# A change to a kernel

A Trainium2 kernel in raw Bass. Each change is traced through the code before it is run; then its result is given, and at the end why.

## The inputs

From the reference program:

~~~python
D_MODEL = 1024
BATCH = 1
SEQ = 1024
DEPTH = 2
CHUNK = 64
HEAD_DIM = 64
MIX_WIDTH = D_MODEL
H_A = 4
BAND_A = 9
REL_CLIP = 128
H_B = 4
KV_B = 2
WINDOW_B = 128
BAND_B = WINDOW_B // CHUNK
H_C = 4
DQK_C = HEAD_DIM // 2
DV_C = HEAD_DIM
H_D = 4
H_IDX = 4
D_IDX = 32
TOPK_MAX = 256
Q_BLOCK = 128
D_FF = 4 * D_MODEL
ROPE_THETA = 10000.0
LN_EPS = 1e-5
DEEPNORM_ALPHA = (2 * DEPTH) ** 0.25
DEEPNORM_BETA = (8 * DEPTH) ** -0.25
IN_SIZES = (
    H_A * HEAD_DIM, H_A * HEAD_DIM, H_A * HEAD_DIM,
    H_B * HEAD_DIM, KV_B * HEAD_DIM, KV_B * HEAD_DIM,
    H_C * 2 * DQK_C, H_C * 2 * DQK_C, H_C * DV_C,
    H_D * HEAD_DIM, HEAD_DIM, HEAD_DIM,
    H_IDX * D_IDX, D_IDX, H_IDX,
)
P_IN = sum(IN_SIZES)
kernel_name = "hybrid_chunk_causal_headgroups"
_drawn_inputs = setup_inputs
def setup_inputs(seed: int = 0) -> dict:
    key = jax.random.key(seed)
    ks = jax.random.split(key, 11)
    f32 = jnp.float32
    return {
        "x": jax.random.normal(ks[0], (BATCH, SEQ, D_MODEL), f32),
        "w_in": jax.random.normal(ks[1], (DEPTH, D_MODEL, P_IN), f32) * D_MODEL ** -0.5,
        "rel_bias": jax.random.normal(ks[2], (DEPTH, H_A, 2 * REL_CLIP + 1), f32) * 0.1,
        "sinks": jax.random.normal(ks[3], (DEPTH, H_B), f32) * 0.5,
        "diff_lambda": jax.random.normal(ks[4], (DEPTH, 4, DQK_C), f32) * 0.1,
        "diff_subln_g": 1.0 + 0.02 * jax.random.normal(ks[5], (DEPTH, DV_C), f32),
        "w_out": jax.random.normal(ks[6], (DEPTH, MIX_WIDTH, D_MODEL), f32) * (MIX_WIDTH ** -0.5 * DEEPNORM_BETA),
        "ln_g": 1.0 + 0.02 * jax.random.normal(ks[7], (DEPTH, 2, D_MODEL), f32),
        "ln_b": 0.02 * jax.random.normal(ks[8], (DEPTH, 2, D_MODEL), f32),
        "w_up": jax.random.normal(ks[9], (DEPTH, D_MODEL, D_FF), f32) * D_MODEL ** -0.5,
        "w_down": jax.random.normal(ks[10], (DEPTH, D_FF, D_MODEL), f32) * (D_FF ** -0.5 * DEEPNORM_BETA),
    }
def setup_inputs(seed=0):
    import zlib
    import numpy as np
    out = dict(_drawn_inputs(seed))
    spreads = {}
    factors = {'rel_bias': 32.944, 'sinks': 8.0, 'diff_lambda': 6.775, 'diff_subln_g': 8.0}
    for name, (base, spread) in spreads.items():
        noise = np.random.default_rng([zlib.crc32(name.encode()), seed]).standard_normal(out[name].shape)
        drawn = base * np.exp(spread * noise) if base else spread * noise
        out[name] = __import__('jax').numpy.asarray(drawn.astype(out[name].dtype))
    for name, factor in factors.items():
        out[name] = (out[name] * factor).astype(out[name].dtype)
    return out
~~~

## The kernel

This version passes the check below. Parts that the changes do not touch are left out, as marked.

~~~python
from contextlib import ExitStack
import numpy as np
import concourse.bass as bass
from concourse import mybir
F32 = mybir.dt.float32
F32R = mybir.dt.float32r
BF16 = mybir.dt.bfloat16
I32 = mybir.dt.int32
U8 = mybir.dt.uint8
ALU = mybir.AluOpType
ACT = mybir.ActivationFunctionType
AX_X = mybir.AxisListType.X
D_MODEL, SEQ, DEPTH, CHUNK, HD = 1024, 1024, 2, 64, 64
P = 128
TILES = SEQ // P
KT = D_MODEL // P
H = 4
# ... lines 18 to 20 left out
H_IDX, D_IDX = 4, 32
DQK_C = 32
LN_EPS = 1e-5
ALPHA = (2 * DEPTH) ** 0.25
BIG = 1e30
W = 512
BLK = 256
A_Q, A_K, A_V = 0, 256, 512
B_Q, B_K, B_V = 768, 1024, 1152
C_Q, C_K, C_V = 1280, 1536, 1792
D_Q, D_K, D_V = 2048, 2304, 2368
I_Q, P_IN = 2432, 2596
N_ABC, N_D, N_I = D_Q, I_Q - D_Q, P_IN - I_Q
GROUPS = [(I_Q, P_IN), (D_Q, I_Q)] + [(W * j, W * j + W) for j in (2, 3, 1, 0)]
RING = 4
# ... lines 36 to 39 left out
B_W = 2 * P
FF_CHUNKS = D_FF // W
FIRST_SEL = TOPK // P
SEL = list(range(FIRST_SEL, TILES))
SEL_N = [P * (i + 1) for i in SEL]
SEL_AT = [sum(SEL_N[:j]) for j in range(len(SEL))]
NSEL = len(SEL)
BY_DVE, BY_ACT = [4, 3, 1], [5, 2, 0]
COL = {j: c for c, j in enumerate(BY_DVE + BY_ACT)}
# ... lines 49 to 96 left out
RELEASE = _plan_releases()
HEADS = [(kind, h) for kind in "CABD" for h in range(H)]
DV = HD
JOBS = [(hd, m) for hd in range(len(HEADS)) for m in range(2 if HEADS[hd][0] == "C" else 1)]
C_JOBS = 2 * H
SCALE = {"A": HD ** -0.5, "B": HD ** -0.5, "C": DQK_C ** -0.5, "D": HD ** -0.5}
SLOT = [0, 1, 0, 1] + [2, 0, 1] * 4
# ... lines 104 to 118 left out
    for job, (hd, _) in enumerate(JOBS):
        kind = HEADS[hd][0]
# ... lines 121 to 125 left out
STEPS = list(_steps())
N_STEPS = len(STEPS)
FIRST_STEP = [min(n for n, z in enumerate(STEPS) if z[0] == j) for j in range(len(JOBS))] + [N_STEPS]
HALF_END = [n for n, z in enumerate(STEPS) if z[6]]
HALF_OF = {n: m for m, n in enumerate(HALF_END)}
LAG, TURN_LAG = 2, 5
LAST_STEPS = TURN_LAG + 1
def first_key(kind, i):
    return {"A": max(0, i - BAND_T + 1), "B": max(0, i - 1)}.get(kind, 0)
def pieces(job):
    kind = HEADS[JOBS[job][0]][0]
    for i in range(TILES):
# ... lines 138 to 141 left out
        if cut <= i:
            yield i, 1 if k0 < cut else 0, cut, i + 1
PIECES = [list(pieces(j)) for j in range(len(JOBS))]
PIECE_BASE = [sum(len(z) for z in PIECES[:j]) for j in range(len(JOBS) + 1)]
def at_step(n):
    if n >= N_STEPS:
# ... lines 148 to 177 stand in the diff
        S = {n: ctx.enter_context(nc.semaphore(n)) for n in sem_names}
        w_loaded = [ctx.enter_context(nc.semaphore(f"w_loaded{j}")) for j in range(RAW_RING)]
        stacked = [ctx.enter_context(nc.semaphore(f"stacked{j}")) for j in range(3)]
        const_loaded = ctx.enter_context(nc.semaphore("const_loaded"))
# ... lines 182 to 187 left out
        def tensor(name, shape, dtype, offset=None):
            size = int(np.prod(shape[1:])) * mybir.dt.size(dtype)
            return nc.alloc_sbuf_tensor_at(name, [P] + list(shape[1:]), dtype,
                                           offset=region(size) if offset is None else offset)
# ... lines 192 to 195 left out
        raw_i = tensor("raw_i", [P, TILES, N_I], F32, X0 + score_bytes)
        compared = tensor("compared", [P, 2, SEQ], U8)
        R1 = region(8 * D_MODEL * TILES)
        xhi = tensor("xhi", [P, KT, SEQ], F32R, R1)
# ... lines 200 to 207 stand in the diff
        r += 8 * H * P + 6 * P
        oe = [tensor(f"oe{j}", [P, W], F32, r + 4 * W * j) for j in range(2)]
        r += 8 * W
        mT = tensor("mT", [P, P], F32R, r)
# ... lines 212 to 216 left out
        R2 = region(4 * TILES * (N_ABC + N_D + 11))
        row = [BLK, BLK, V_ROW, BLK, BLK + 2, BLK, BLK, V_ROW]
        place = [R2 + 4 * TILES * sum(row[:b]) for b in range(9)]
        raw01 = tensor("raw01", [P, 2, TILES, BLK], F32, R2)
        raw = [raw01[:, 0], raw01[:, 1]] + [tensor(f"raw{b}", [P, TILES, row[b]], F32, place[b]) for b in range(2, 8)]
        v_a, v_c = (raw[b][:].rearrange("p t (h d) -> p t h d", d=HD + 1) for b in (2, 7))
# ... lines 223 to 228 stand in the diff
        ik = tensor("ik", [P, SEQ], F32R, R2 + 4 * SEQ * (4 + H_IDX))
        mhi = tensor("mhi", [P, KT, SEQ], F32R, R2)
        mlo = tensor("mlo", [P, KT, SEQ], F32R, R2 + 4 * KT * SEQ)
        hhi = [tensor(f"hhi{j}", [P, 4, SEQ], F32R, R2 + 32 * SEQ * j) for j in range(2)]
        hlo = [tensor(f"hlo{j}", [P, 4, SEQ], F32R, R2 + 32 * SEQ * j + 16 * SEQ) for j in range(2)]
        gain = tensor("gain", [P, D_MODEL], F32, R2 + 4 * TILES * N_ABC)
# ... lines 235 to 237 left out
        wlo = [tensor(f"wlo{j}", [P, W], F32R) for j in range(RING)]
        V0 = region(16 * SEQ)
        rot1 = tensor("rot1", [P, SEQ], F32, V0)
        rot2 = tensor("rot2", [P, SEQ], F32, V0 + 4 * SEQ)
        relu_i = [tensor(f"relu_i{j}", [P, SEQ], F32, V0 + 4 * SEQ * (2 + j)) for j in range(2)]
        hidden = [tensor(f"hidden{j}", [P, W], F32, V0 + 4 * W * j) for j in range(4)]
# ... lines 244 to 256 stand in the diff
        bias_lo = tensor("bias_lo", [P, H, 2 * P], F32R, R1 + blk_bytes + 8 * H * P)
        selmask = tensor("selmask", [P, 2 * sum(SEL_N)], BF16, X0)
        signs = tensor("signs", [P, 2, SEQ], BF16, X0 + score_bytes + 8 * SEQ)
        const_raw = tensor("const_raw", [P, 5 * P], F32, V0)
        ident_r = tensor("ident_r", [P, P], F32R)
        ident = ident_r[:].bitcast(F32)
        ident_bf = tensor("ident_bf", [P, P], BF16)
        cs64 = tensor("cs64", [P, 2, TILES, 32], F32)
        cs32 = tensor("cs32", [P, 2, TILES, 16], F32)
# ... lines 266 to 271 stand in the diff
        lam4 = tensor("lam4", [P, 4, DQK_C], F32, V0 + 8 * SEQ)
        lam0 = tensor("lam0", [P, 2], F32)
        subln = tensor("subln", [P, DV], F32)
        ldot = tensor("ldot", [P, 2], F32)
# ... lines 276 to 279 left out
        count = tensor("count", [P, NSEL], F32)
# ... lines 281 to 286 left out
        flip = tensor("flip", [P, NSEL], I32)
# ... lines 288 to 302 left out
        ps = ctx.enter_context(nc.psum_tensor("ps", [P, 8, W], F32))
        def block(c0, n, t0=0, nt=TILES):
            return raw[c0 // BLK][:, t0:t0 + nt, c0 % BLK:c0 % BLK + n]
        first = ctx.enter_context(ExitStack())
        blk = first.enter_context(nc.Block())
        @blk.sync
        def _(sp):
            sp.dma_start(const_raw[:, 0:P], ident_in).then_inc(const_loaded, 16)
            sp.dma_start(const_raw[:, P:5 * P], bmask_in).then_inc(const_loaded, 16)
            sp.dma_start(cs64[:], cs64_in).then_inc(const_loaded, 16)
            sp.dma_start(cs32[:], cs32_in).then_inc(const_loaded, 16)
            sp.dma_start(selc[:], selc_in).then_inc(const_loaded, 16)
            for t in range(TILES):
                sp.dma_start(x[:, t, :], x_in[0, P * t:P * t + P, :]).then_inc(x_first[t], 16)
            sp.wait_ge(const_loaded, 80)
# ... lines 318 to 358 left out
        def _(sp):
# ... lines 360 to 364 left out
            def stack(hd):
                kind, h = HEADS[hd]
                tiles, earlier = stacks[SLOT[hd]], slot_before(hd)
                sp.wait_ge(S["qk_lo"], 4 * (hd // 2 + 1))
                if earlier is not None:
# ... lines 370 to 387 stand in the diff
                                 ).then_inc(stacked[SLOT[hd]], 16)
            for n in range(N_SLABS):
                if n == STACK_SLAB:
                    for hd in range(len(HEADS)):
                        stack(hd)
                if n >= RAW_RING:
                    sp.wait_ge(S["w_lo"], n - RAW_RING + 1)
                src, k, a, b = slab_source(n)
                sp.dma_start(wraw[n % RAW_RING][:, 0:b - a],
                             src[bass.ds(layer, 1), P * k:P * k + P, a:b].rearrange("a p n -> (a p) n")
# ... lines 398 to 424 stand in the diff
                if n >= RING:
                    done, value = RELEASE[n - RING]
                    pool.wait_ge(S[done], value)
                if n in BY_SCALAR:
                    pool.wait_ge(S["w_hi_act"], BY_SCALAR.index(n) + 1)
# ... lines 430 to 433 left out
                nc.gpsimd.tensor_tensor(wlo[j][:, 0:w], loaded, whi[j][:, 0:w].bitcast(F32),
                                        ALU.subtract).then_inc(S["w_lo"], 1)
        @blk.tensor
        def _(pe):
# ... lines 438 to 471 left out
            turn_stream(of_x, 0, before=lambda t: pe.wait_ge(x_first[t], 16))
            pe.wait_ge(S["t_lo"], 16)
            def project(part):
                g, half = PARTS[part]
                def free(bank):
                    if half == 0:
                        pe.wait_ge(S["p_out"], bank + 1)
                    elif half == 1:
                        pe.wait_ge(S["p_out"], 8 + bank - 4 + 1)
                    elif g == 2:
                        pe.wait_ge(S["i_relu"], NSEL * H_IDX)
                    elif g > 2:
                        pe.wait_ge(S["p_out"], 8 * (g - 1) + bank + 1)
                a, b = GROUPS[g]
                tiles, bank0 = (range(TILES), 0) if half is None else (range(4 * half, 4 * half + 4), 4)
# ... lines 487 to 490 left out
            pe.wait_ge(S["p_out"], 4)
# ... lines 492 to 499 left out
            pe.wait_ge(S["p_out"], 16)
            pe.wait_ge(S["ik_lo"], 4)
            pe.wait_ge(S["i_stacked"], 16 * 3 * (H_IDX + 1))
            for v in range(NSEL * H_IDX):
# ... lines 504 to 507 left out
                for c in range(0, n, W):
                    e = min(n, c + W)
                    last = mm(ps[:, bank + c // W, 0:e - c], iq[h][0:3 * D_IDX, P * i:P * i + P],
                              ik[0:3 * D_IDX, c:e], start=True, stop=True)
# ... lines 512 to 527 stand in the diff
                    last = nc.tensor.transpose(ps[:, 4, P * t:P * t + P], src, ident)
                last.then_inc(S["qk_ready"], 1)
            def score(job, p):
                hd, m = JOBS[job]
                kind, h = HEADS[hd]
                i, _, ka, kb = PIECES[job][p]
# ... lines 534 to 543 stand in the diff
                if kind == "C":
                    q, k = tiles[2 * m:2 * m + 2]
                    last = mm(o, q[0:3 * DQK_C, at_q], k[0:3 * DQK_C, at_k], start=True, stop=not masked)
                else:
                    mm(o, tiles[0][:, at_q], tiles[1][:, at_k], start=True, stop=False)
                    last = mm(o, tiles[2][0:96, at_q], tiles[3][0:96, at_k], start=False, stop=not masked)
                if masked:
                    n = P * (kb - ka)
                    last = mm(o[:, n - CHUNK:n], first_half, minus_big[:], start=False, stop=True)
# ... lines 553 to 561 stand in the diff
                hd, m = JOBS[job]
                kind, h = HEADS[hd]
                if n == FIRST_STEP[job]:
                    pe.wait_ge(S["m_row"], 16 * (job + 1))
                    if kind == "A":
                        pe.wait_ge(S["bias_t_ready"], 1)
                    if kind == "D":
                        pe.wait_ge(S["masks_ready"], NSEL)
# ... lines 570 to 573 left out
                tiles = stacks[SLOT[hd]]
# ... lines 575 to 606 left out
            def pv(n):
                job, kt, a, b, half, fresh, end = STEPS[n]
                kind, h = HEADS[JOBS[job][0]]
                turn = 2 * job + half
                pe.wait_ge(S["p_done"], n + 1)
                if turn >= 2:
                    pe.wait_ge(S["o_evac"], turn - 1)
                mm(ps[0:HD + 1, 5 + turn % 2, P * (a - 4 * half):P * (b - 4 * half)], values(kind, h, kt),
# ... lines 615 to 624 stand in the diff
            pe.wait_ge(S["roped"], 1)
            for j in range(4):
                turn_qk(0, j)
            for p in range(len(PIECES[0])):
# ... lines 629 to 643 left out
            pe.wait_ge(S["mix_done"], 1)
            turn_stream(of_mix, 16)
            pe.wait_ge(S["t_lo"], 32)
            for half in range(2):
                for k in range(KT):
                    for g in range(2):
# ... lines 650 to 652 left out
                        for b in range(4):
                            t, bank = 4 * half + b, 4 * g + b
                            if k == 0 and half:
                                pe.wait_ge(S["o_sum"], bank + 1)
                            hi, lo = mhi[:, k, P * t:P * t + P], mlo[:, k, P * t:P * t + P]
# ... lines 658 to 660 left out
                            if k == KT - 1:
                                last.then_inc(S["o_ready"], 1)
                        if k < KT - 1:
                            last.then_inc(S["w_used"], 1)
            pe.wait_ge(S["o_sum"], 12)
            turn_stream(of_x, 32, range(4), lambda t: pe.wait_ge(S["ln_done"], t + 1))
            pe.wait_ge(S["o_sum"], 16)
# ... lines 668 to 709 left out
            def down_by_tokens(c):
                pe.wait_ge(S["u_lo"], 8 * (c + 1))
                for half in range(2):
                    for f in range(4):
                        for col in range(2):
# ... lines 715 to 717 left out
                            for b in range(4):
# ... lines 719 to 721 left out
                                hi, lo = (z[c % 2][:, f, P * t:P * t + P] for z in (hhi, hlo))
# ... lines 723 to 738 left out
        def _(act):
# ... lines 740 to 746 left out
            def weights_hi(slabs):
                for n in slabs:
                    done, value = RELEASE[n - RING]
# ... lines 750 to 755 left out
            def take_projection(g, tiles=range(TILES)):
                a, b = GROUPS[g]
                for t in tiles:
# ... lines 759 to 777 left out
                    last.then_inc(S["p_out"], 1)
# ... lines 779 to 788 left out
            for j in range(4):
                n, dst = (P, iq_parts[0]) if j < 2 else (D_IDX, ik_parts[0])
# ... lines 791 to 795 left out
            for h in range(H_IDX + 1):
                act.wait_ge(S["ik_lo"], 2 if h < H_IDX else 4)
                for j, part in enumerate((0, 1, 0) if h < H_IDX else (0, 0, 1)):
                    dst, src, row = (iq[h], iq_parts[part], D_IDX * h) if h < H_IDX else (ik, ik_parts[part], 0)
# ... lines 800 to 811 left out
            for bit in range(31):
                act.wait_ge(S["k_candidate"], bit + 1)
                for m, j in enumerate(BY_ACT):
# ... lines 815 to 817 left out
                    nc.scalar.activation(signs[:, (3 * bit + m) % 2, 0:n],
                                         scores[:, SEL_AT[j]:SEL_AT[j] + n], ACT.Sign,
                                         bias=cand[:, c:c + 1].bitcast(F32),
                                         accum_out=count[:, c:c + 1]).then_inc(S["k_counted"], 1)
                if bit + 1 in TAKE_AFTER:
                    take_projection(TAKE_AFTER[bit + 1])
            for g in range(2 + len(TAKE_AFTER), len(GROUPS)):
                take_projection(g)
            act.dma_start(bias_a[:], of_layer(bias_in).rearrange("h p n -> p h n")
                          ).then_inc(S["bias_loaded"], 16)
            act.dma_start(bias_raw[:], of_layer(bias_t_in).rearrange("h p n -> p h n")
# ... lines 829 to 838 stand in the diff
                kind, h = HEADS[hd]
                act.wait_ge(S["m_turned"], job + 1)
                if job:
                    act.wait_ge(S["m_row"], 16 * job)
                nc.scalar.activation(mT[0:TILES, :], ps[0:TILES, 4, 0:P], ACT.Copy).then_inc(S["m_copied"], 1)
                if kind == "B":
                    if h >= 2:
                        act.wait_ge(S["o_out"], 2 * job - 2)
                    nc.scalar.activation(es[:, h % 2, :], mr[:, job % 2, :].bitcast(F32), ACT.Exp, bias=sinks[:, h:h + 1],
                                         scale=SCALE["B"]).then_inc(S["es_ready"], 1)
                act.wait_ge(S["m_copied"], job + 1)
                row = stacks[SLOT[hd]][2 * m if kind == "C" else 2][96:97, :]
                act.dma_start(row.bitcast(F32), mT[0:TILES, :].bitcast(F32)).then_inc(S["m_row"], 16)
            def exponent(n):
# ... lines 853 to 856 left out
                nc.scalar.activation(probT[n % 4][:, 0:P * (b - a)], ps[:, 2 + n % 2, 0:P * (b - a)], ACT.Exp,
                                     scale=SCALE[HEADS[JOBS[job][0]][0]]).then_inc(S["p_done"], 1)
            def evacuate(turn):
                act.wait_ge(S["pv_done"], HALF_END[turn] + 1)
                if turn >= 2:
                    act.wait_ge(S["o_turned"], turn - 1)
                nc.scalar.activation(oe[turn % 2][0:65, :], ps[0:65, 5 + turn % 2, :], ACT.Copy).then_inc(S["o_evac"], 1)
# ... lines 864 to 875 left out
            def load_norm(j):
                for dst, src in ((gain, ln_g), (shift, ln_b)):
                    act.dma_start(dst[:], of_layer(src)[j:j + 1, :].partition_broadcast(P).rearrange(
                        "p a d -> p (a d)")).then_inc(S["gb_loaded"], 16)
            act.wait_ge(S["mix_done"], 1)
            act.dma_start(x[:], resid.rearrange("(t p) d -> p t d", p=P)).then_inc(S["x_loaded"], 16)
# ... lines 882 to 885 left out
            def relu(n):
                act.wait_ge(S["u_ready"], n + 1)
# ... lines 888 to 890 left out
                nc.scalar.activation(hidden[n % 4][:], ps[:, 2 * f + half, :], ACT.Relu).then_inc(S["u_relu"], 1)
# ... lines 892 to 914 left out
        def _(dve):
            v_ = nc.vector
            steps = [0]
            def then(ins):
                steps[0] += 1
                ins.then_inc(S["chain"], 1)
                dve.wait_ge(S["chain"], steps[0])
# ... lines 922 to 933 left out
            def split_lo(dst, hi, base, groups=range(16)):
                for n in groups:
                    t, c = divmod(n, 2)
                    dve.wait_ge(S["t_hi"], base + n + 1)
                    at_ = (slice(None), slice(4 * c, 4 * c + 4), slice(P * t, P * t + P))
                    v_.tensor_tensor(dst[at_], ps[:, turn_bank(base + n), :].rearrange("p (j q) -> p j q", j=4),
                                     hi[at_].bitcast(F32), ALU.subtract).then_inc(S["t_lo"], 1)
            def rope(v, heads, cs, half, t0, nt, scratch):
                v = v.rearrange("p t (h s d) -> p t h s d", s=2, d=half)
                a, b = v[:, :, :, 0, :], v[:, :, :, 1, :]
                shape = (P, nt, heads, half)
                cos, sin = (cs[:, j, t0:t0 + nt, :].unsqueeze(2).broadcast_to(shape) for j in range(2))
                n = nt * heads * half
                u, w = (z[:, 0:n].rearrange("p (t h d) -> p t h d", t=nt, h=heads) for z in scratch)
                v_.tensor_tensor(u, b, sin, ALU.mult)
                then(v_.tensor_tensor(w, a, sin, ALU.mult))
                v_.tensor_tensor(a, a, cos, ALU.mult)
                then(v_.tensor_tensor(b, b, cos, ALU.mult))
                v_.tensor_tensor(a, a, u, ALU.subtract)
                then(v_.tensor_tensor(b, b, w, ALU.add))
            split_lo(xlo, xhi, 0)
            dve.wait_ge(S["misc_loaded"], 64)
            for j in range(2):
                then(v_.tensor_tensor_reduce(out=ldum[:], in0=lam4[:, 2 * j, :], in1=lam4[:, 2 * j + 1, :],
                                             scale=1.0, scalar=0.0, op0=ALU.mult, op1=ALU.add,
# ... lines 959 to 969 left out
            for j in range(4):
                n, (hi, lo) = (P, iq_parts) if j < 2 else (D_IDX, ik_parts)
                at_ = (slice(0, n), slice(W * (j % 2), W * (j % 2) + W))
# ... lines 973 to 975 left out
            for v in range(NSEL * H_IDX):
# ... lines 977 to 981 left out
                if h == 0:
                    ins = v_.tensor_scalar(acc, r_, wi[:, i, 0:1], None, ALU.mult)
                else:
                    ins = v_.scalar_tensor_tensor(out=acc, in0=r_, scalar=wi[:, i, h:h + 1], in1=acc,
# ... lines 986 to 991 left out
            for j in range(NSEL):
                ins = v_.memset(scores[0:CHUNK, SEL_AT[j] + SEL_N[j] - CHUNK:SEL_AT[j] + SEL_N[j]], -3e38)
# ... lines 994 to 1010 left out
            for j in COL:
                ins = v_.tensor_scalar(seg(j), seg(j), sgn[:, COL[j]:COL[j] + 1], None, ALU.mult)
# ... lines 1013 to 1035 left out
            for j in COL:
                ins = v_.tensor_scalar(seg(j), seg(j), sgn[:, COL[j]:COL[j] + 1], None, ALU.mult)
            then(ins)
            dve.wait_ge(S["p_out"], 8 * 4)
            for c0 in (C_Q, C_K):
                rope(block(c0, BLK), 8, cs32, 16, 0, TILES, (rot1, rot2))
            v_.memset(flip[:], 0).then_inc(S["roped"], 1)
            def above():
                for j in COL:
                    then(compare(j, thr[:, COL[j]:COL[j] + 1], ALU.is_gt, count2))
                then(v_.tensor_scalar(count2[:], count2[:], -1.0, float(TOPK), ALU.mult, ALU.add))
            def select(j):
                n, c = SEL_N[j], COL[j]
                eq, run = late1[:, 0:n], late2[:, 0:n]
                then(v_.tensor_scalar(eq, seg(j), thr[:, c:c + 1], None, ALU.is_equal))
                then(v_.tensor_tensor_scan(run, eq, eq, 0.0, ALU.add, ALU.max))
                then(v_.scalar_tensor_tensor(out=eq, in0=run, scalar=count2[:, c:c + 1], in1=eq,
                                             op0=ALU.is_le, op1=ALU.mult))
                then(v_.scalar_tensor_tensor(out=eq, in0=seg(j), scalar=thr[:, c:c + 1], in1=eq,
                                             op0=ALU.is_gt, op1=ALU.add))
                mask = selmask[:, 2 * SEL_AT[j]:2 * SEL_AT[j] + n]
                v_.tensor_scalar(mask, eq, -1.0, BIG, ALU.add, ALU.mult).then_inc(S["masks_ready"], 1)
                dve.wait_ge(S["masks_ready"], j + 1)
# ... lines 1059 to 1061 left out
            def turn_bias():
# ... lines 1063 to 1067 left out
                v_.tensor_tensor(bias_lo[:], bias_raw[:], bias_hi[:].bitcast(F32), ALU.subtract
                                 ).then_inc(S["bias_t_ready"], 1)
            def largest(job, p):
                hd, m = JOBS[job]
                kind, h = HEADS[hd]
                i, c, ka, kb = PIECES[job][p]
                s_, n = PIECE_BASE[job] + p, P * (kb - ka)
                dve.wait_ge(S["s_ready"], s_ + 1)
                if s_ >= 2:
                    dve.wait_ge(S["s_max"], s_ - 1)
                if kind == "C" or (kind == "D" and i < FIRST_SEL):
                    add = zero[:, 0:1].broadcast_to((P, n))
                elif kind == "A":
                    add = bias_a[:, h, 2 * P - n:2 * P] if kb == i + 1 else farmask[:, 3 * P - n:3 * P]
                elif kind == "B":
                    add = bmask[:, B_W - n:B_W]
                else:
# ... lines 1085 to 1091 stand in the diff
                kind = HEADS[JOBS[job][0]][0]
                first = min([i for i, c, _, _ in PIECES[job] if c == 1], default=TILES)
                dve.wait_ge(S["s_max"], PIECE_BASE[job + 1])
                a, b = nm[:, job % 2, 0, :], nm[:, job % 2, 1, :]
                if first < TILES:
                    then(v_.tensor_tensor(a[:, first:TILES], a[:, first:TILES], b[:, first:TILES], ALU.min))
                v_.tensor_scalar(mr[:, job % 2, :], a, 1.0 / SCALE[kind], None, ALU.mult).then_inc(S["m_ready"], 1)
            def take_output(turn):
                job, half = divmod(turn, 2)
# ... lines 1101 to 1107 stand in the diff
                    then(v_.tensor_tensor(total, o[:, :, HD:65], es[:, h % 2, 4 * half:4 * half + 4].unsqueeze(2), ALU.add))
                    then(v_.reciprocal(rinv[:], rinv[:]))
                else:
                    then(v_.reciprocal(total, o[:, :, HD:65]))
                if m:
                    then(v_.tensor_scalar(rinv[:], rinv[:], nlam[:, 0:1], None, ALU.mult))
                at_ = mix[:, "ABCD".index(kind), 4 * half:4 * half + 4, HD * h:HD * h + HD]
                dst = other[:] if m else at_
                v_.tensor_tensor(dst, o[:, :, 0:HD], total.broadcast_to((P, 4, HD)), ALU.mult).then_inc(S["o_out"], 1)
                if m:
                    dve.wait_ge(S["o_out"], turn + 1)
# ... lines 1119 to 1124 left out
            def norm_c(t0):
                o = mix[:, 2, t0:t0 + 4, :].rearrange("p t (h d) -> p t h d", d=HD)
                shape = (P, 4, H, HD)
                sc = rs1[:, 4 * t0:4 * t0 + 16].rearrange("p (t h) -> p t h", t=4).unsqueeze(3)
                then(v_.tensor_tensor(o, o, sc.broadcast_to(shape), ALU.mult))
# ... lines 1130 to 1136 stand in the diff
                hd, m = JOBS[job]
                kind, h = HEADS[hd]
                if job == 0:
                    dve.wait_ge(S["bias_loaded"], 16)
                    then(v_.tensor_copy(far[:].unsqueeze(2), bias_a[:, :, 0:1]))
                if job in (1, 2):
                    scale_bias(2 * (job - 1))
                    scale_bias(2 * (job - 1) + 1)
                if job == 3:
                    dve.wait_ge(S["bias_t_loaded"], 16)
# ... lines 1147 to 1178 stand in the diff
                largest(0, p)
            row_max(0)
            for n in range(N_STEPS + LAST_STEPS):
                for p in pieces_at(n):
                    largest(at_step(n)[0] + 1, p)
                if pair_turn_at(n):
# ... lines 1185 to 1193 stand in the diff
            split_lo(mlo, mhi, 16)
            dve.wait_ge(S["x_loaded"], 16)
            def statistics(t, col):
                v_.bn_stats(bn[:, t, col, :], x[:, t, W * col:W * col + W]).then_inc(S["halves"], 1)
            def sum_out(half):
                for n in range(8 * half, 8 * half + 8):
                    g, t = n // 4 % 2, 4 * half + n % 4
                    dve.wait_ge(S["o_ready"], n + 1)
                    xs = x[:, t, W * g:W * g + W]
                    v_.scalar_tensor_tensor(out=xs, in0=xs, scalar=ALPHA, in1=ps[:, n % 8, :],
                                            op0=ALU.mult, op1=ALU.add).then_inc(S["o_sum"], 1)
                    if n > 8 * half:
                        dve.wait_ge(S["o_sum"], n)
                        statistics(4 * half + (n - 1) % 4, (n - 1) // 4 % 2)
                dve.wait_ge(S["o_sum"], 8 * half + 8)
                statistics(4 * half + 3, 1)
            def norm(t0, halves):
                dve.wait_ge(S["halves"], halves)
                for t in range(t0, t0 + 4):
                    ins = v_.bn_aggr(mv[:, t, :], bn[:, t, :, :])
# ... lines 1214 to 1216 left out
                for t in range(t0, t0 + 4):
# ... lines 1218 to 1220 left out
                    v_.scalar_tensor_tensor(out=xs, in0=xs, scalar=rs1[:, t - t0:t - t0 + 1], in1=shift[:],
                                            op0=ALU.mult, op1=ALU.add).then_inc(S["ln_done"], 1)
            sum_out(0)
            dve.wait_ge(S["gb_loaded"], 32)
# ... lines 1225 to 1229 left out
            def square(n):
                dve.wait_ge(S["u_relu"], n + 1)
                v_.tensor_tensor(hidden[n % 4][:], hidden[n % 4][:], hidden[n % 4][:], ALU.mult
                                 ).then_inc(S["u_square"], 1)
            def hidden_lo(n):
                c, f, half = hidden_place(n)
                at_ = (slice(None), f, slice(W * half, W * half + W))
                dve.wait_ge(S["u_hi"], n + 1)
                v_.tensor_tensor(hlo[c % 2][at_], hidden[n % 4][:], hhi[c % 2][at_].bitcast(F32),
                                 ALU.subtract).then_inc(S["u_lo"], 1)
# ... lines 1240 to 1245 left out
            def sum_down(first, count_):
                for n in range(first, first + count_):
# ... lines 1248 to 1250 left out
                    if c == 0:
                        ins = v_.scalar_tensor_tensor(out=xs, in0=xs, scalar=ALPHA, in1=ps[:, bank, :],
                                                      op0=ALU.mult, op1=ALU.add)
                    else:
                        ins = v_.tensor_tensor(xs, xs, ps[:, bank, :], ALU.add)
# ... lines 1256 to 1321 left out
~~~

## The check

Each version is built for the chip and then run in the instruction-level simulator with its race detector on. The run must end, and the outputs must be finite and agree with the reference within bounds. A version can fail by a data race, a semaphore race, a deadlock, NaN or inf, wrong values, a read of memory that it has not written, or a refusal by the build. The simulator fills memory that was never written with NaN and refuses most reads of bytes that still belong to an earlier tile.

## Change 1, to the kernel above

~~~diff
--- before.py
+++ after.py
@@ -148,30 +148,49 @@
         return len(JOBS) - 1, n - FIRST_STEP[-2], N_STEPS - FIRST_STEP[-2]
     j = STEPS[n][0]
     return j, n - FIRST_STEP[j], FIRST_STEP[j + 1] - FIRST_STEP[j]
+S_BANKS = (0, 1, 7)
 def pieces_at(n):
     j, g, total = at_step(n)
-    if j + 1 >= len(JOBS) or g >= total:
+    if j + 1 >= len(JOBS) or g >= total - 4:
         return []
-    span, count = -(-total * 5 // 8), len(PIECES[j + 1])
-    return [p for p in range(count) if p * span // count == g]
+    count = len(PIECES[j + 1])
+    return [p for p in range(count) if p * (total - 4) // count == g]
+def maxima_done_at(n):
+    j, g, total = at_step(n)
+    return j + 1 < len(JOBS) and g == total - 4
 def max_turn_at(n):
     j, g, total = at_step(n)
-    return j + 1 < len(JOBS) and g == -(-total * 5 // 8) + 1
-PAIR_JOB = {1: 1}
-for _p in range(2, len(HEADS) // 2):
-    PAIR_JOB[_p] = max(j for j, z in enumerate(JOBS) if z[0] == 2 * _p - 2)
+    return j + 1 < len(JOBS) and g == total - 3
+PAIR_AT = {1: (1, 1), 2: (5, 1), 3: (7, 1), 4: (8, 1), 5: (10, 1), 6: (11, 6), 7: (16, 1)}
+PARTS_OF = [0, 0, 0, 0, 1, 0, 1, 0]
 def pair_turn_at(n):
     j, g, _ = at_step(n)
-    for p, job in PAIR_JOB.items():
-        if job == j and 1 <= g <= 4:
-            return p, g - 1
+    for p, (job, first) in PAIR_AT.items():
+        if job == j and 0 <= g - first < 4:
+            return p, g - first
     return None
+def _misc_turns():
+    for j in range(4):
+        yield "qk_lo", 4 * 0 + j
+    yield "m_copied", 0
+    for n in range(N_STEPS + LAST_STEPS):
+        if pair_turn_at(n):
+            p, j = pair_turn_at(n)
+            yield "qk_lo", 4 * p + j
+        if max_turn_at(n):
+            yield "m_copied", at_step(n)[0] + 1
+        if n - TURN_LAG in HALF_OF:
+            yield "o_out", HALF_OF[n - TURN_LAG]
+MISC = list(_misc_turns())
+def misc_before(name, n):
+    at_ = MISC.index((name, n))
+    return MISC[at_ - 1] if at_ else None
 def build(nc, x_in, w_in, bias_in, sinks_in, lam_in, subln_in, w_out, ln_g, ln_b, w_up, w_down,
           ident_in, cs64_in, cs32_in, bmask_in, lam0_in, selc_in, bias_t_in, resid, out):
     with ExitStack() as ctx:
         sem_names = """w_hi w_hi_act w_lo w_used t_ready t_hi t_lo p_ready p_out i_rope i_turned i_out
             i_ready i_relu i_acc roped qk_ready s_ready s_max m_ready m_turned m_copied m_row st_ready p_done pv_done
-            o_evac o_turned o_out es_ready ones_set bias_t_loaded bias_t_ready masks_ready mix_done o_ready o_sum x_loaded gb_loaded ln_done u_ready u_relu u_square
+            o_evac o_turned o_out es_ready ones_set bias_t_loaded bias_t_ready masks_ready pool_chain pool_roped mix_done o_ready o_sum x_loaded gb_loaded ln_done u_ready u_relu u_square
             u_hi u_lo d_ready d_sum resid_saved halves stored misc_loaded bias_loaded bias_ready chain lam_exp lam_dot
             k_candidate k_counted
             qk_hi qk_lo ik_hi ik_lo i_stacked""".split()
@@ -200,8 +219,7 @@
         xlo = tensor("xlo", [P, KT, SEQ], F32R, R1 + 4 * KT * SEQ)
         mix = tensor("mix", [P, 4, TILES, W // 2], F32, R1)
         r = R1 + 4 * TILES * D_MODEL
-        q_parts = [tensor(f"q_part{j}", [P, SEQ], F32R, r + 4 * SEQ * j) for j in range(2)]
-        k_parts = [tensor(f"k_part{j}", [P, SEQ], F32R, r + 4 * SEQ * (2 + j)) for j in range(2)]
+        parts_at = r
         r += 16 * SEQ
         bias_a = tensor("bias_a", [P, H, 2 * P], F32, r)
         farmask = tensor("farmask", [P, 3 * P], BF16, r + 8 * H * P)
@@ -223,6 +241,8 @@
         v_b = raw[4][:, :, P:BLK + 2].rearrange("p t (h d) -> p t h d", d=HD + 1)
         raw_d = tensor("raw_d", [P, TILES, N_D + 1], F32, place[8])
         blk_bytes = 4 * TILES * BLK
+        q_parts, k_parts = ([[tensor(f"{side}_part{b}{j}", [P, SEQ], F32R, start + 4 * SEQ * (j0 + j)) for j in range(2)]
+                             for b, start in enumerate((parts_at, R2))] for side, j0 in (("q", 0), ("k", 2)))
         iq_parts = [tensor(f"iq_part{j}", [P, SEQ], F32R, R2 + 4 * SEQ * j) for j in range(2)]
         ik_parts = [tensor(f"ik_part{j}", [P, SEQ], F32R, R2 + 4 * SEQ * (2 + j)) for j in range(2)]
         iq = [tensor(f"iq{j}", [P, SEQ], F32R, R2 + 4 * SEQ * (4 + j)) for j in range(H_IDX)]
@@ -244,13 +264,13 @@
         assert score_bytes + 16 * SEQ <= 4 * SEQ * TILES + 512
         stacks = [[tensor(f"stack{s_}{j}", [P, SEQ], F32R, place + 4 * SEQ * j) for j in range(4)]
                   for s_, place in enumerate((X0 + score_bytes, V0, place[5]))]
-        late1 = tensor("late1", [P, SEQ], F32, place[7])
-        late2 = tensor("late2", [P, SEQ], F32, place[7] + 4 * SEQ)
+        late1 = tensor("late1", [P, SEQ], F32, V0)
+        late2 = tensor("late2", [P, SEQ], F32, V0 + 4 * SEQ)
         free_d = R1 + 3 * blk_bytes
-        junk = [tensor("junk", [P, SEQ], F32, free_d), late1]
+        junk = [tensor("junk", [P, SEQ], F32, free_d), tensor("junk_d", [P, SEQ], F32, place[7])]
         turn1 = tensor("turn1", [P, W], F32, free_d + 8 * W)
         turn2 = tensor("turn2", [P, W], F32, free_d + 12 * W)
-        squares = tensor("squares", [P, 4, BLK], F32, free_d + 8 * W)
+        squares = tensor("squares", [P, 4, BLK], F32, place[7] + 4 * SEQ)
         other = tensor("other", [P, 4, HD], F32, R1 + 8 * H * P)
         bias_raw = tensor("bias_raw", [P, H, 2 * P], F32, R1)
         bias_hi = tensor("bias_hi", [P, H, 2 * P], F32R, R1 + blk_bytes)
@@ -266,6 +286,7 @@
         bmask = tensor("bmask", [P, B_W], BF16)
         bmask_t = tensor("bmask_t", [P, B_W], BF16)
         zero = tensor("zero", [P, 1], F32)
+        zero_p = tensor("zero_p", [P, 1], F32)
         selc = tensor("selc", [P, 3, NSEL], F32)
         sinks = tensor("sinks", [P, H], F32)
         nsinks = tensor("nsinks", [P, H], F32)
@@ -370,18 +391,19 @@
                     sp.wait_ge(S["st_ready"], FIRST_STEP[max(j for j, z in enumerate(JOBS) if z[0] == earlier) + 1])
                 elif SLOT[hd] == 2:
                     sp.wait_ge(S["qk_ready"], 8)
-                    sp.wait_ge(S["ones_set"], 7)
+                    sp.wait_ge(S["ones_set"], 2)
                 r0 = HD * (h % 2)
+                qp, kp = (z[PARTS_OF[hd // 2]] for z in (q_parts, k_parts))
                 if kind == "C":
                     moves = [(tiles[2 * m + side], DQK_C * x, parts[x_part], r0 + DQK_C * m, DQK_C)
                              for m in range(2)
-                             for side, parts, order in ((0, q_parts, (0, 1, 0)), (1, k_parts, (0, 0, 1)))
+                             for side, parts, order in ((0, qp, (0, 1, 0)), (1, kp, (0, 0, 1)))
                              for x, x_part in enumerate(order)]
                 else:
                     rk = {"A": r0, "B": HD * (h // 2), "D": 0}[kind]
-                    moves = [(tiles[0], 0, q_parts[0], r0, HD), (tiles[0], HD, q_parts[1], r0, HD),
-                             (tiles[1], 0, k_parts[0], rk, HD), (tiles[1], HD, k_parts[0], rk, HD),
-                             (tiles[2], 0, q_parts[0], r0, HD), (tiles[3], 0, k_parts[1], rk, HD)]
+                    moves = [(tiles[0], 0, qp[0], r0, HD), (tiles[0], HD, qp[1], r0, HD),
+                             (tiles[1], 0, kp[0], rk, HD), (tiles[1], HD, kp[0], rk, HD),
+                             (tiles[2], 0, qp[0], r0, HD), (tiles[3], 0, kp[1], rk, HD)]
                 assert len(moves) == STACK_DMAS[kind]
                 for dst, to, src, row, n in moves:
                     sp.dma_start(dst[to:to + n, :].bitcast(F32), src[row:row + n, :].bitcast(F32)
@@ -398,27 +420,56 @@
                              ).then_inc(w_loaded[n % RAW_RING], 16)
         @blk.gpsimd
         def _(pool):
-            def ones_rows():
-                pool.wait_ge(S["roped"], 1)
+            chained = [0]
+            def then(ins):
+                chained[0] += 1
+                ins.then_inc(S["pool_chain"], 1)
+                pool.wait_ge(S["pool_chain"], chained[0])
+            def fill(dst, value):
+                then(nc.gpsimd.memset(dst.bitcast(F32), value))
+            def turn(v, heads, t0, nt):
+                v = v.rearrange("p t (h s d) -> p t h s d", s=2, d=HD // 2)
+                a, b = v[:, :, :, 0, :], v[:, :, :, 1, :]
+                shape = (P, nt, heads, HD // 2)
+                cos, sin = (cs64[:, j, t0:t0 + nt, :].unsqueeze(2).broadcast_to(shape) for j in range(2))
+                u, w = (z[:, 0:nt * heads * (HD // 2)].rearrange("p (t h d) -> p t h d", t=nt, h=heads) for z in (turn1, turn2))
+                then(nc.gpsimd.tensor_tensor(u, b, sin, ALU.mult))
+                then(nc.gpsimd.tensor_tensor(w, a, sin, ALU.mult))
+                then(nc.gpsimd.tensor_tensor(a, a, cos, ALU.mult))
+                then(nc.gpsimd.tensor_tensor(b, b, cos, ALU.mult))
+                then(nc.gpsimd.tensor_tensor(a, a, u, ALU.subtract))
+                then(nc.gpsimd.tensor_tensor(b, b, w, ALU.add))
+            def beside_attention():
+                pool.wait_ge(S["masks_ready"], NSEL)
                 pool.wait_ge(S["w_lo"], STACK_SLAB)
-                for m, (slot, side) in enumerate(((0, 1), (0, 3), (1, 1), (1, 3))):
-                    nc.gpsimd.memset(stacks[slot][side][96:97, :].bitcast(F32), 1.0).then_inc(S["ones_set"], 1)
-                    pool.wait_ge(S["ones_set"], m + 1)
+                for slot in range(2):
+                    for side in (1, 3):
+                        fill(stacks[slot][side][96:97, :], 1.0)
+                nc.gpsimd.memset(zero_p[:], 0.0).then_inc(S["ones_set"], 1)
+                pool.wait_ge(S["ones_set"], 1)
+                pool.wait_ge(S["p_out"], 8 * len(GROUPS))
+                for t0 in (0, 4):
+                    turn(block(B_Q, BLK, t0, 4), 4, t0, 4)
+                turn(block(B_K, P), 2, 0, TILES)
+                nc.gpsimd.memset(zero_p[:], 0.0).then_inc(S["pool_roped"], 1)
+                pool.wait_ge(S["pool_roped"], 1)
                 pool.wait_ge(S["qk_ready"], 8)
-                nc.gpsimd.memset(stacks[2][3][HD:96, :].bitcast(F32), 0.0).then_inc(S["ones_set"], 1)
-                pool.wait_ge(S["ones_set"], 5)
-                nc.gpsimd.memset(stacks[2][2][HD:96, :].bitcast(F32), 0.0).then_inc(S["ones_set"], 1)
-                pool.wait_ge(S["ones_set"], 6)
+                fill(stacks[2][3][HD:96, :], 0.0)
+                fill(stacks[2][2][HD:96, :], 0.0)
                 nc.gpsimd.memset(stacks[2][3][96:97, :].bitcast(F32), 1.0).then_inc(S["ones_set"], 1)
+                pool.wait_ge(S["ones_set"], 2)
+                for t0 in range(0, TILES, 2):
+                    turn(raw_d[:, t0:t0 + 2, 0:5 * HD], 5, t0, 2)
+                nc.gpsimd.memset(zero_p[:], 0.0).then_inc(S["pool_roped"], 1)
+                pool.wait_ge(S["pool_roped"], 2)
                 for slot, hd in ((0, 2), (1, 3)):
-                    pool.wait_ge(S["ones_set"], 7 + slot)
                     pool.wait_ge(S["st_ready"], FIRST_STEP[2 * hd + 2])
                     nc.gpsimd.memset(stacks[slot][3][HD:96, :].bitcast(F32), 0.0).then_inc(S["ones_set"], 1)
-                pool.wait_ge(S["ones_set"], 9)
+                    pool.wait_ge(S["ones_set"], 3 + slot)
             rounded = 0
             for n in range(N_SLABS):
                 if n == STACK_SLAB:
-                    ones_rows()
+                    beside_attention()
                 _, _, a, b = slab_source(n)
                 j, w, loaded = n % RING, b - a, wraw[n % RAW_RING][:, 0:b - a]
                 pool.wait_ge(w_loaded[n % RAW_RING], 16 * (n // RAW_RING + 1))
@@ -512,16 +563,17 @@
                 last.then_inc(S["i_ready"], 1)
             for part in range(3, len(PARTS)):
                 project(part)
+            def misc_wait(name, n):
+                before = misc_before(name, n)
+                if before:
+                    pe.wait_ge(S[before[0]], before[1] + 1)
             def turn_qk(p, j):
                 kind, h = HEADS[2 * p]
                 q = {"A": A_Q, "B": B_Q, "C": C_Q, "D": 0}[kind] + HD * h
                 k = {"A": A_K + HD * h, "B": B_K, "C": C_K + HD * h, "D": D_K - D_Q}[kind]
                 if j == 0 and kind in "BD":
-                    pe.wait_ge(S["roped"], 2 if kind == "B" else 3)
-                if 4 * p + j:
-                    pe.wait_ge(S["qk_lo"], 4 * p + j)
-                if p and j == 0:
-                    pe.wait_ge(S["m_copied"], PAIR_JOB[p] + 1)
+                    pe.wait_ge(S["pool_roped"], 1 if kind == "B" else 2)
+                misc_wait("qk_lo", 4 * p + j)
                 for t in range(4):
                     tt, c = 4 * (j % 2) + t, q if j < 2 else k
                     src = raw_d[:, tt, c:c + P] if kind == "D" else raw[c // BLK][:, tt, c % BLK:c % BLK + P]
@@ -534,10 +586,10 @@
                 s_ = PIECE_BASE[job] + p
                 if p == 0 and m == 0:
                     pe.wait_ge(stacked[SLOT[hd]], stacked_count(hd))
-                    pe.wait_ge(S["ones_set"], max(4, min(9, hd + 3)))
-                if s_ >= 2:
-                    pe.wait_ge(S["s_max"], s_ - 1)
-                o = ps[:, s_ % 2, 0:P * (kb - ka)]
+                    pe.wait_ge(S["ones_set"], max(1, min(4, hd - 2)))
+                if s_ >= 3:
+                    pe.wait_ge(S["s_max"], s_ - 2)
+                o = ps[:, S_BANKS[s_ % 3], 0:P * (kb - ka)]
                 masked = kb == i + 1 and (kind == "C" or (kind == "D" and i < FIRST_SEL))
                 at_q, at_k = slice(P * i, P * i + P), slice(P * ka, P * kb)
                 tiles = stacks[SLOT[hd]]
@@ -553,9 +605,7 @@
                 last.then_inc(S["s_ready"], 1)
             def turn_max(job):
                 pe.wait_ge(S["m_ready"], job + 1)
-                pe.wait_ge(S["qk_lo"], 4 * (1 + max([0] + [p for p in PAIR_JOB if PAIR_JOB[p] < job])))
-                if job:
-                    pe.wait_ge(S["m_copied"], job)
+                misc_wait("m_copied", job)
                 nc.tensor.transpose(ps[0:TILES, 4, 0:P], mr[:, job % 2, :].bitcast(F32), ident).then_inc(S["m_turned"], 1)
             def score_t(n):
                 job, kt, a, b, _, _, _ = STEPS[n]
@@ -615,10 +665,9 @@
                    probT[n % 4][:, 0:P * (b - a)], start=fresh, stop=end).then_inc(S["pv_done"], 1)
             def turn_out(turn):
                 pe.wait_ge(S["o_evac"], turn + 1)
-                if turn:
-                    pe.wait_ge(S["o_out"], turn)
+                misc_wait("o_out", turn)
                 for t in range(4):
-                    last = nc.tensor.transpose(ps[:, 7, 65 * t:65 * t + 65], oe[turn % 2][0:65, P * t:P * t + P],
+                    last = nc.tensor.transpose(ps[:, 4, 65 * t:65 * t + 65], oe[turn % 2][0:65, P * t:P * t + P],
                                                ident[0:65, 0:65])
                 last.then_inc(S["o_turned"], 1)
             pe.wait_ge(S["p_out"], 8 * len(GROUPS))
@@ -829,10 +878,11 @@
                           ).then_inc(S["bias_t_loaded"], 16)
             def take_turn(p, j):
                 act.wait_ge(S["qk_ready"], 4 * p + j + 1)
-                if j == 0 and p >= 1:
-                    for hd in (2 * p - 2, 2 * p - 1):
+                earlier = [e for e in range(p) if PARTS_OF[e] == PARTS_OF[p]]
+                if j == 0 and earlier:
+                    for hd in (2 * earlier[-1], 2 * earlier[-1] + 1):
                         act.wait_ge(stacked[SLOT[hd]], stacked_count(hd))
-                dst = (q_parts if j < 2 else k_parts)[0][:, W * (j % 2):W * (j % 2) + W]
+                dst = (q_parts if j < 2 else k_parts)[PARTS_OF[p]][0][:, W * (j % 2):W * (j % 2) + W]
                 nc.scalar.activation(dst, ps[:, 4, :], ACT.Copy).then_inc(S["qk_hi"], 1)
             def take_max(job):
                 hd, m = JOBS[job]
@@ -1085,7 +1135,7 @@
                     at_ = 2 * SEL_AT[i - FIRST_SEL]
                     add = selmask[:, at_ + P * ka:at_ + P * kb]
                 v_.tensor_tensor_reduce(
-                    out=junk[kind == "D"][:, W * (s_ % 2):W * (s_ % 2) + n], in0=ps[:, s_ % 2, 0:n], in1=add, scale=-SCALE[kind],
+                    out=junk[kind == "D"][:, W * (s_ % 2):W * (s_ % 2) + n], in0=ps[:, S_BANKS[s_ % 3], 0:n], in1=add, scale=-SCALE[kind],
                     scalar=nsinks[:, h:h + 1] if kind == "B" else 3e38,
                     op0=ALU.add, op1=ALU.min, accum_out=nm[:, job % 2, c, i:i + 1]).then_inc(S["s_max"], 1)
             def row_max(job):
@@ -1101,7 +1151,7 @@
                 hd, m = JOBS[job]
                 kind, h = HEADS[hd]
                 dve.wait_ge(S["o_turned"], turn + 1)
-                o = ps[:, 7, 0:260].rearrange("p (t d) -> p t d", d=65)
+                o = ps[:, 4, 0:260].rearrange("p (t d) -> p t d", d=65)
                 total = rinv[:].unsqueeze(2)
                 if kind == "B":
                     dve.wait_ge(S["es_ready"], h + 1)
@@ -1130,7 +1180,7 @@
                 then(v_.tensor_tensor(o, o, subln[:].unsqueeze(1).unsqueeze(1).broadcast_to(shape), ALU.mult))
             def take_lo(p, j):
                 at_ = (slice(None), slice(W * (j % 2), W * (j % 2) + W))
-                hi, lo = q_parts if j < 2 else k_parts
+                hi, lo = (q_parts if j < 2 else k_parts)[PARTS_OF[p]]
                 dve.wait_ge(S["qk_hi"], 4 * p + j + 1)
                 v_.tensor_tensor(lo[at_], ps[:, 4, :], hi[at_].bitcast(F32), ALU.subtract).then_inc(S["qk_lo"], 1)
             def between(job):
@@ -1147,32 +1197,16 @@
                     turn_bias()
                     then(v_.memset(farmask[:], 0.0))
                     then(v_.memset(farmask[CHUNK:P, 0:CHUNK], -BIG))
-                if job in (4, 5):
-                    rope(block(B_Q, BLK, 4 * (job - 4), 4), 4, cs64, 32, 4 * (job - 4), 4, (turn1, turn2))
-                if job == 6:
-                    rope(block(B_K, P), 2, cs64, 32, 0, TILES, (turn1, turn2))
-                    v_.memset(flip[:], 0).then_inc(S["roped"], 1)
-                if job in (7, 8):
-                    for t0 in (4 * (job - 7), 4 * (job - 7) + 2):
-                        rope(raw_d[:, t0:t0 + 2, 0:5 * HD], 5, cs64, 32, t0, 2, (turn1, turn2))
-                if job == 8:
-                    v_.memset(flip[:], 0).then_inc(S["roped"], 1)
-                if job == 9:
-                    above()
-                if job == 10:
-                    select(0)
-                    select(1)
-                if job == 11:
-                    select(2)
-                if job in (12, 13, 14):
-                    select(job - 9)
                 if job in (8, 9):
                     square_c(4 * (job - 8))
-                if job == 11:
+                if job == 10:
                     then(v_.tensor_scalar(ms[:], ms[:], 1.0 / HD, LN_EPS, ALU.mult, ALU.add))
                     rsqrt(ms[:], 32, rs1[:], rs2[:], rsi)
-                if job in (15, 16):
-                    norm_c(4 * (job - 15))
+                if job in (11, 16):
+                    norm_c(4 * (job // 16))
+            above()
+            for j in range(NSEL):
+                select(j)
             for j in range(4):
                 take_lo(0, j)
             for p in range(len(PIECES[0])):
@@ -1185,9 +1219,8 @@
                     take_lo(*pair_turn_at(n))
                 if n - TURN_LAG in HALF_OF:
                     take_output(HALF_OF[n - TURN_LAG])
-                if n < N_STEPS and at_step(n)[1] == -(-at_step(n)[2] * 5 // 8):
-                    if at_step(n)[0] + 1 < len(JOBS):
-                        row_max(at_step(n)[0] + 1)
+                if maxima_done_at(n):
+                    row_max(at_step(n)[0] + 1)
                     between(at_step(n)[0])
             dve.wait_ge(S["o_out"], 2 * len(JOBS))
             v_.memset(flip[:], 0).then_inc(S["mix_done"], 1)
~~~

### Trace

1. Hunks, in order.
   - Schedule: maxima pieces spread over `total - 4` steps; new `maxima_done_at`, `PAIR_AT`, `PARTS_OF`; `max_turn_at` gets a new condition. `MISC` lists every user of PSUM bank 4. New semaphores `pool_chain`, `pool_roped`.
   - Memory: two sets of `q_parts`/`k_parts`, at `parts_at` and `R2`; `late1`/`late2` at `V0`; `junk_d` and `squares` in `place[7]`; new `zero_p`.
   - SP: `ones_set` 7 becomes 2; parts chosen per pair.
   - Pool: ropes B and D, and sets the rows of ones and zeros.
   - PE: `misc_wait`; score banks 0, 1, 7; `turn_out` into bank 4.
   - ACT: the stacked wait follows the last pair using the same parts.
   - DVE: new banks; B/D ropes removed; `above` and `select` precede attention; `row_max` and `between` sit under `maxima_done_at`.

2. Step counts. The `STEPS` body is left out. A causal head would need 4 + 8 = 12 key steps, a B head 4 + 5 = 9; A appears to give 12. Span is 8 or 5. With 12 pieces, p = 0, 6, 11 land at g = 0, 4, 7; row maximum at 8, its transpose at 9. For B: last piece g = 4, then 5 and 6. Dropping the outer `n < N_STEPS` guard loses only `between(19)`, which has no branch.

3. Score banks. `if s_ >= 3: pe.wait_ge(S["s_max"], s_ - 2)`: piece 3 reuses bank 0 and waits for one completed maximum; piece 5 reuses bank 7 and waits for 3. DVE reads `S_BANKS[s_ % 3]` with the same index. Banks 2, 3 belong to `probT` input and 5, 6 to the outputs, so bank 7 is free once `turn_out` has left it. Projections are excluded by `pe.wait_ge(S["p_out"], 8 * len(GROUPS))`. The junk halves alternate by `s_ % 2`, held by `s_max >= s_ - 1`.

4. Bank 4 now has three users. Can one transpose overwrite an unread result? `misc_wait` waits for the previous entry's last reader: `qk_lo` after ACT then DVE have read; `m_copied` after ACT; `o_out` after DVE's final multiply, whose earlier reads are chained. First trips: (0,0) has no predecessor, (0,1) waits `qk_lo >= 1`, maximum 0 waits `qk_lo >= 4`. Values equal index + 1, and each semaphore has one ordered producer. The bank-times-quadrant exclusion the Trainium skill demands in PSUM is thus met.

5. Does `MISC` order match issue order? Coincident steps are job 11 g = 9 (pair 6, j = 3, with maximum 12) and g = 4 where a pair meets the previous job's second output: half end at g = 11, plus 5. `MISC` puts pair first, then maximum, then output; DVE does `take_lo` before `take_output`. The PE and ACT loop bodies (629–643, 864–875) are left out, so their order within a step is unconfirmed. An opposite order there would deadlock; no printed line shows one.

6. Parts sets. Set 1 fills 16384 bytes from `R2`, exactly `raw01`, which holds A's Q and K. Pair 4 at job 8 is its first user, and `earlier` is empty. Is A still being read? Pair 3 is turned at job 7, PE order places it before pair 4, and ACT waits `qk_ready >= 17`. Pair 6 reuses set 1 after heads 8 and 9 are stacked; head 9 (slot 1, predecessor head 6 = job 10) needs `st_ready` at the start of job 11, while pair 6 begins at job 11 g = 6. No cycle. Set 0: pair 5 waits on heads 6, 7; pair 7 on heads 10, 11. Head 11 waits for job 12 to end, well before job 16.

7. Are the stacks in time? Head 2 is scored in job 3 and turned in job 1; head 4 in job 7, turned in job 5; head 12 in job 15, turned in job 11, slot 1 freed after job 13; head 14 in job 17, turned in job 16, slot 0 freed after job 15. All precede need.

8. `ones_set`: 1 follows the four chained fills of slots 0 and 1; 2 follows slot 2; 3 and 4 clear slot 0, 1 tail rows after `FIRST_STEP[6]` and `FIRST_STEP[8]`. Score waits `max(1, min(4, hd - 2))`: heads 0–3 get 1, head 4 gets 2, head 5 (slot 0) 3, head 6 (slot 1) 4. These match. SP writes rows 0–63 there, disjoint from 64–96.

9. Pool's deadlock question: it waits `masks_ready` (DVE before attention), its own `w_lo`, `p_out`, `qk_ready >= 8` (pair 1, job 1, needing only slots 0 and 1 with `ones_set` 1), then `st_ready`. PE needs `pool_roped` 1 at job 8 and 2 at job 11. Head 4 needs `ones_set` 2, which lies after the B rope and `qk_ready` 8. Each requirement is earlier in the order, so none closes a loop.

10. Pool roping. Operands are all SBUF float32, which the engine can reach. Consecutive Pool instructions are no barrier between its cores, according to the Trainium skill; every step waits on `pool_chain`. Scratch: 4·4·32 = 512, 8·2·32 = 512, 2·5·32 = 320, within `W`. `turn1`/`turn2` occupy `free_d` + 4096 to + 8192, once `xhi`; `p_out` 48 closes its reads. They also lie under mix D, written first in job 16, after `pool_roped` 2 reached PE. DVE's `squares` left those bytes, and `junk` ends at + 4096.

11. `squares` and `junk_d` lie over C's V block: 8192 bytes inside it. `square_c(0)` runs in job 8 g = 8; DVE took turn 15 at g = 4, behind `o_turned`, `o_evac`, `pv_done`. C's values are dead by then. Statistics end in job 9, `rsqrt` job 10, `norm_c(0)` job 11 and `norm_c(4)` job 16 through `4 * (job // 16)`. Good.

12. `late1`/`late2` at `V0` collide with `rot1`/`rot2` and stack slot 1. The rope's last operation is chained; SP's stack 1 waits `qk_lo >= 4`, which DVE increments after all selects; Pool's fill waits `masks_ready` NSEL. `selmask` replaces each score segment after its chained read; `above()` counts all segments first.

13. Removed waits: `roped` 2 and 3 are replaced by `pool_roped`; the old `qk_lo`/`m_copied` pair by `MISC`. `take_max` for B head 2 needs `o_out >= 26`, whose turn 25 is taken at job 13 g = 4, ahead of g = 6.

14. Weighing: no fault follows from printed lines. The riskiest new access is the shared bank 4, closed by `pe.wait_ge(S[before[0]], before[1] + 1)`. The remaining doubt is a deadlock if the unseen per-step order disagrees with `MISC`. The forecast is a pass.

Verdict before the run: it passes the check (chance of passing: 77 in 100).

### Result

The version passed the check. It also gave the right result on a Trainium2 chip.

## Why change 1 passed

A near version failed with a data race:

~~~text
RaceCondition: Single-core race (core 0)
WRITE(stack11_123) without proper synchronization with prior op READ(late2_131) which is DVE instruction #333, but this WRITE is only synchronized with DVE instructions through #313.
[cut]
~~~

From that version to this one:

~~~diff
--- before.py
+++ after.py
@@ -441,5 +441,5 @@
                 then(nc.gpsimd.tensor_tensor(b, b, w, ALU.add))
             def beside_attention():
-                pool.wait_ge(S["roped"], 1)
+                pool.wait_ge(S["masks_ready"], NSEL)
                 pool.wait_ge(S["w_lo"], STACK_SLAB)
                 for slot in range(2):
~~~

The riskiest place is the new home of the selection scratch. The change moves `late2` to `V0 + 4 * SEQ`, and `stack11` (slot 1, tile 1) starts at that same address: 4096 bytes per partition each, a full overlap. Pool's third fill writes `stacks[1][1][96:97, :]`, while DVE's `select` writes and reads `late2`, as `run`, on all partitions.

`pool.wait_ge(S["masks_ready"], NSEL)` keeps it right. Each `select` reads `run` in a `then(...)` operation, and only afterwards issues the mask operation that increments `masks_ready`. At NSEL every scratch read has therefore completed.

The near version waited on `S["roped"]` instead. That increment comes after the C ropes but before `above()` and every `select`. The message says so: the WRITE to `stack11_123` is ordered with DVE only through #313, likely the `roped` memset, while the READ of `late2_131` is #333, likely the `scalar_tensor_tensor` that takes `run`. The `w_lo` wait added no order against DVE.

The deciding rule comes from the code and the message: two tiles at one address, used by different engines with no barrier between, need a wait on an increment that comes only once the last access to the first has completed. SP's copies into slot 1 were held separately by `qk_lo` at 4, which DVE increments after all selects.

The trace in hindsight. The forecast was right. Step 12 decided it: it named the overlap of `late1`/`late2` with stack slot 1 and closed it with "Pool's fill waits `masks_ready` NSEL", the very line the near version lacked. 

Step 14 ranked bank 4 as riskiest, while the tested neighbour broke at `V0`. Steps 2 and 5 rested on the left-out `_steps` and loop bodies. Step 5's list of coincidences may be short: if an A head's first half ends at g = 3, its output also meets pair 6, j = 2, at g = 8 of job 11. The pass settles the doubt about a deadlock from the per-step order.

To carry over. When scratch that only compute instructions access is moved onto bytes that a later tile also uses, find the first write by every engine into that tile and check that an `all_engine_barrier` lies between or that its wait is on an increment that comes only once the scratch's last access has completed, not on an earlier milestone of the same engine.
